# A change to a kernel

A Trainium2 kernel in raw Bass. Each change is traced through the code before it is run; then its result is given, and at the end why.

## The inputs

From the reference program:

~~~python
D_MODEL = 1024
BATCH = 1
SEQ = 256
DEPTH = 2
N_A = DEPTH // 2
N_B = DEPTH - N_A
FOX_HEADS = 16
FOX_HEAD_DIM = D_MODEL // FOX_HEADS
DIFF_HEADS = 8
DIFF_HEAD_DIM = D_MODEL // (2 * DIFF_HEADS)
DIFF_V_DIM = 2 * DIFF_HEAD_DIM
N_EXPERTS = 16
N_GROUPS = 4
EXPERTS_PER_GROUP = N_EXPERTS // N_GROUPS
TOP_K = 2
D_EXPERT = 512
Q_BLOCK = 128
DEEPNORM_ALPHA = (2 * DEPTH) ** 0.25
DEEPNORM_BETA = (8 * DEPTH) ** -0.25
LN_EPS = 1e-5
NEG_INF = -1e30
kernel_name = "yoco_fox_diffattn_grouped_moe_deepnorm_adaln"
_drawn_inputs = setup_inputs
def setup_inputs(seed: int = 0) -> dict:
    key = jax.random.key(seed)
    keys = jax.random.split(key, 32)
    f32 = jnp.float32
    D = D_MODEL
    kd = DIFF_HEADS * DIFF_HEAD_DIM
    def normal(i, shape, scale):
        return scale * jax.random.normal(keys[i], shape, f32)
    x = normal(0, (BATCH, SEQ, D), 1.0)
    c = normal(1, (BATCH, D), 1.0)
    ada_w = normal(2, (DEPTH, D, 6 * D), 0.5 * D ** -0.5)
    ada_b = normal(3, (DEPTH, 6 * D), 0.02)
    ln_attn_g = 1.0 + normal(4, (DEPTH, D), 0.02)
    ln_attn_b = normal(5, (DEPTH, D), 0.02)
    ln_ffn_g = 1.0 + normal(6, (DEPTH, D), 0.02)
    ln_ffn_b = normal(7, (DEPTH, D), 0.02)
    fox_w_in = jnp.concatenate([
        normal(8, (N_A, D, 2 * D), D ** -0.5),
        normal(9, (N_A, D, D), DEEPNORM_BETA * D ** -0.5),
        normal(10, (N_A, D, FOX_HEADS), D ** -0.5),
    ], axis=-1)
    fox_b_f = 3.0 + normal(11, (N_A, FOX_HEADS), 1.0)
    fox_w_o = normal(12, (N_A, D, D), DEEPNORM_BETA * D ** -0.5)
    kv_ada_w = normal(13, (D, 2 * D), 0.5 * D ** -0.5)
    kv_ada_b = normal(14, (2 * D,), 0.02)
    kv_w = jnp.concatenate([
        normal(15, (D, 2 * kd), D ** -0.5),
        normal(16, (D, DIFF_HEADS * DIFF_V_DIM), DEEPNORM_BETA * D ** -0.5),
    ], axis=-1)
    diff_w_q = normal(17, (N_B, D, 2 * kd), D ** -0.5)
    diff_lambda = normal(18, (N_B, 4, DIFF_HEAD_DIM), 0.1)
    diff_norm_g = 1.0 + normal(19, (N_B, DIFF_V_DIM), 0.02)
    diff_w_o = normal(20, (N_B, DIFF_HEADS * DIFF_V_DIM, D), DEEPNORM_BETA * D ** -0.5)
    router_w = normal(21, (D, N_EXPERTS), D ** -0.5)
    router_b = normal(22, (N_EXPERTS,), 0.01)
    moe_w_gate = normal(23, (DEPTH, N_EXPERTS, D, D_EXPERT), D ** -0.5)
    moe_w_up = normal(24, (DEPTH, N_EXPERTS, D, D_EXPERT), D ** -0.5)
    moe_w_down = normal(25, (DEPTH, N_EXPERTS, D_EXPERT, D), DEEPNORM_BETA * D_EXPERT ** -0.5)
    return {"x": x, "c": c, "ada_w": ada_w, "ada_b": ada_b,
            "ln_attn_g": ln_attn_g, "ln_attn_b": ln_attn_b, "ln_ffn_g": ln_ffn_g, "ln_ffn_b": ln_ffn_b,
            "fox_w_in": fox_w_in, "fox_b_f": fox_b_f, "fox_w_o": fox_w_o,
            "kv_ada_w": kv_ada_w, "kv_ada_b": kv_ada_b, "kv_w": kv_w,
            "diff_w_q": diff_w_q, "diff_lambda": diff_lambda, "diff_norm_g": diff_norm_g, "diff_w_o": diff_w_o,
            "router_w": router_w, "router_b": router_b,
            "moe_w_gate": moe_w_gate, "moe_w_up": moe_w_up, "moe_w_down": moe_w_down}
def setup_inputs(seed=0):
    import zlib
    import numpy as np
    out = dict(_drawn_inputs(seed))
    spreads = {}
    factors = {'kv_ada_b': 3.612, 'diff_norm_g': 8.0}
    for name, (base, spread) in spreads.items():
        noise = np.random.default_rng([zlib.crc32(name.encode()), seed]).standard_normal(out[name].shape)
        drawn = base * np.exp(spread * noise) if base else spread * noise
        out[name] = __import__('jax').numpy.asarray(drawn.astype(out[name].dtype))
    for name, factor in factors.items():
        out[name] = (out[name] * factor).astype(out[name].dtype)
    return out
~~~

## The kernel

This version passes the check below. Parts that the changes do not touch are left out, as marked.

~~~python
import math
from contextlib import ExitStack
import concourse.bass as bass
from concourse import mybir
ALU = mybir.AluOpType
ACT = mybir.ActivationFunctionType
AX = mybir.AxisListType
F32 = mybir.dt.float32
I32 = mybir.dt.int32
P = 128
RING = 6
CAP = 64
BIG = 1e30
FAR = 1e33
def build(nc, x, c, ada_w, ada_b, ln_attn_g, ln_attn_b, ln_ffn_g, ln_ffn_b, fox_w_in, fox_b_f, fox_w_o,
          kv_ada_w, kv_ada_b, kv_w, diff_w_q, diff_lambda, diff_norm_g, diff_w_o,
          router_w, router_b, moe_w_gate, moe_w_up, moe_w_down, out):
    DEPTH, D, _ = ada_w.shape
    S = x.shape[1]
    NE = router_w.shape[1]
# ... lines 21 to 24 left out
    NB = S // P
# ... lines 26 to 35 left out
    def ada_pieces(which, group):
        first = len(pieces)
        for b in range(4):
            col = 2048 * group + 512 * b
            pieces.append(ada_dram[which][:, col:col + 512].rearrange("(k p) n -> p k n", p=P))
        return first
    def col_pieces(w, lo, n):
        first = len(pieces)
        for b in range(n):
            pieces.append(w[:, lo + 512 * b:lo + 512 * b + 512].rearrange("(k p) n -> p k n", p=P))
        return first
# ... lines 47 to 58 stand in the diff
    N_KVV = col_pieces(kv_w, 1024, 2)
    N_WQ = col_pieces(diff_w_q[0], 0, 2)
    N_ADA[5] = ada_pieces(2, 1)
    N_ADA[6] = ada_pieces(2, 2)
    N_WO[1] = col_pieces(diff_w_o[0], 0, 2)
# ... lines 64 to 67 left out
    ROW = {}
    for l, g0 in ((0, 0), (1, 4)):
# ... lines 70 to 77 left out
    MODS = [(ROW["sc_a", 0], ROW["sh_a", 0]), (ROW["sc_f", 0], ROW["sh_f", 0]), (ROW["kv_sc"], ROW["kv_sh"]),
            (ROW["sc_a", 1], ROW["sh_a", 1]), (ROW["sc_f", 1], ROW["sh_f", 1])]
    with ExitStack() as ctx:
        def sb(name, shape, dt=F32):
            return ctx.enter_context(nc.sbuf_tensor(name, shape, dt))
        def sem(name):
            return ctx.enter_context(nc.semaphore(name))
        ring = sb("ring", [P, RING, 4096])
        xres = sb("xres", [P, NB, D])
        h = sb("h", [P, NB, D])
        hT = sb("hT", [P, KC, S])
        rows = sb("rows", [P, 11, 512])
        gbc = sb("gbc", [P, D])
        ident = sb("ident", [P, P])
        ones = sb("ones", [P, P])
        before = sb("before", [P, P])
        maskf = sb("maskf", [P, 3 * P])
        dist = sb("dist", [P, 3 * P])
        lane = sb("lane", [P, CAP])
# ... lines 97 to 102 stand in the diff
        rw = sb("rw", [P, KC, NE])
        rb = sb("rb", [P, NE])
# ... lines 105 to 113 left out
        rt = sb("rt", [P, 12, NB * NE])
# ... lines 115 to 117 left out
        pos = sb("pos", [P, NB, NE + 2])
        cnt = sb("cnt", [1, 6, NE])
        arena = sb("arena", [P, 11264])
        ps = ctx.enter_context(nc.psum_tensor("ps", [P, 8, 512], F32))
        taken = [0]
        def part(rowcount, *shape):
            n = math.prod(shape)
            a = arena[0:rowcount, taken[0]:taken[0] + n]
            taken[0] += n
            assert taken[0] <= 11264
            names = "abc"[:len(shape)]
            if len(shape) == 1:
                return a
# ... lines 131 to 136 stand in the diff
        oT = hT
        lg = part(P, 4, 3 * P)
# ... lines 139 to 145 left out
        taken[0] = lg_end - 4 * 3 * P
        fz = part(HF, 4, S)
        taken[0] = 0
# ... lines 149 to 155 left out
        pick = part(P, NB, 2 * CAP)
        put = part(P, NB, 2 * CAP)
        putT = part(P, S)
# ... lines 159 to 162 left out
        oxT = part(P, 4, 2 * CAP)
        osg = part(P, 4, CAP)
# ... lines 165 to 170 stand in the diff
        c_in = sem("c_in")
        small_in = sem("small_in")
        consts = sem("consts")
        csil = sem("csil")
        rows_zero = sem("rows_zero")
        rows_one = sem("rows_one")
        mod_row = sem("mod_row")
        fold_ch = sem("fold_ch")
        gate_mm = sem("gate_mm")
        fold_mm = sem("fold_mm")
        lnx_mm = sem("lnx_mm")
        y_mm = sem("y_mm")
# ... lines 183 to 189 stand in the diff
        f_steps = sem("f_steps")
# ... lines 191 to 209 left out
        x_ready = sem("x_ready")
        rt_mm = sem("rt_mm")
# ... lines 212 to 215 left out
        dch = sem("dch")
        pch = sem("pch")
        ach = sem("ach")
        picked = sem("picked")
# ... lines 220 to 229 left out
        y_ev = [sem("y_ev_a"), sem("y_ev_b")]
# ... lines 231 to 237 stand in the diff
        o_pos = sem("o_pos")
        stored = sem("stored")
        def slot(n):
            return n % RING
        def landed(eng, n, i=None):
            val = 16 * (n // RING + 1)
            eng.wait_ge(full[n % RING], val if i is None else i * 16 + val)
        def spent(eng, n, i=None):
            val = n // RING + 1
            eng.wait_ge(used[n % RING], val if i is None else i + val)
# ... lines 248 to 254 left out
        def turn_bank(m):
            return 4 if m == 3 else 0
        def wcols(n):
            return ring[:, slot(n), :].rearrange("p (k n) -> p k n", k=KC)
        def wdown(n):
# ... lines 260 to 266 stand in the diff
        def number_units():
# ... lines 268 to 309 left out
        def _(sp):
# ... lines 311 to 316 left out
            def expert_loads(l):
                n0 = N_MOE[l]
                with sp.Fori(0, PAIRS) as i:
                    for j in range(6):
# ... lines 321 to 324 left out
                        dst = (wcols, wcols, wdown)[j % 3](n0 + j)
# ... lines 326 to 339 left out
        def _(pool):
# ... lines 341 to 364 left out
            g.iota(lane[:, :], pattern=[[1, CAP]], base=0, channel_multiplier=0,
                   allow_small_or_imprecise_dtypes=True).then_inc(consts, 1)
            g.memset(mhalf[:, :], -0.5).then_inc(consts, 1)
            pool.wait_ge(consts, 9)
            def inv_std(norm):
                for b in range(NB):
                    u = 2 * norm + b
# ... lines 372 to 397 stand in the diff
                                      vec[l, :].rearrange("(j n) -> j n", j=2)).then_inc(small_in, 16)
            act.dma_start(rows[0:97:32, 3, :], kv_ada_b.rearrange("(j n) -> j n", j=4)).then_inc(small_in, 16)
            act.dma_start(wf[:, :, :], fox_w_in[0][:, 3 * D:3 * D + HF].rearrange("(k p) n -> p k n", p=P)).then_inc(small_in, 16)
            act.dma_start(bf[:, :], fox_b_f[0:1, :].rearrange("o n -> n o"), allow_slow_non_contiguous=True).then_inc(small_in, 16)
            act.dma_start(rw[:, :, :], router_w.rearrange("(k p) n -> p k n", p=P)).then_inc(small_in, 16)
            act.dma_start(rb[:, :], router_b.partition_broadcast(P)).then_inc(small_in, 16)
            act.dma_start(lamin[:, :, :], diff_lambda[0].partition_broadcast(P)).then_inc(small_in, 16)
# ... lines 405 to 416 stand in the diff
                unit_filled(act, u)
                if kind == "k":
                    cc = dst
                    link(a.activation(kT[0:64, 2 * cc, :], ps[0:64, u % 4, 0:S], ACT.Copy))
                    a.activation(kT[64:P, 2 * cc + 1, :], ps[64:P, u % 4, 0:S], ACT.Copy).then_inc(pj_ev[0], 1)
                elif kind == "q":
                    a.activation(dst, ps[:, u % 4, 0:S], ACT.Copy, scale=QSCALE).then_inc(pj_ev[0], 1)
# ... lines 424 to 438 left out
            def probs_out(T):
# ... lines 440 to 442 left out
                a.activation(pT[:, T % 2, :], ps[:, 2 + T % 2, 0:3 * P], ACT.Copy).then_inc(pt_ev, 1)
            def gate_out(norm):
# ... lines 445 to 450 stand in the diff
                    act.wait_ge(r_sum, u + 1)
                    a.activation(h[:, b, :], xres[:, b, :], ACT.Square, bias=st[:, 2 + b:3 + b],
                                 accum_out=st[:, 4 + b:5 + b]).then_inc(r_sq, 1)
            def router_exp(l):
                act.wait_ge(rt_dve, l + 1)
                a.activation(rt[:, 1, :], rt[:, 0, :], ACT.Exp).then_inc(rt_act, 1)
            def experts(l):
                n0 = N_MOE[l]
# ... lines 459 to 464 left out
                def overflow(i, j):
                    n = act.value_load(tabn[0:1, bass.ds(i * 2 + j, 1)], min_val=0, max_val=ROUNDS)
                    b = act.value_load(tabb[0:1, bass.ds(i * 2 + j, 1)], min_val=0, max_val=2 * NE * ROUNDS)
                    with act.If(n > 0):
                        with act.Fori(b, b + n) as g:
                            act.wait_ge(o_pe, g * 7 + 1)
                            a.activation(ox[:, :], ps[:, 6, :], ACT.Copy).then_inc(o_act, 1)
                            act.wait_ge(o_pe, g * 7 + 3)
                            a.activation(ox[:, :], ps[:, 6, :], ACT.Copy).then_inc(o_act, 1)
                            act.wait_ge(o_pe, g * 7 + 4)
# ... lines 475 to 480 stand in the diff
                turned_out(9 * l)
                with act.Fori(0, PAIRS) as i:
# ... lines 483 to 486 left out
                    a.activation(gu[:, 0, :], ps[:, 4, :], ACT.Copy).then_inc(gu_ev[0], 1)
# ... lines 488 to 514 left out
            gate_out(0)
# ... lines 516 to 521 stand in the diff
            turned(2)
# ... lines 523 to 544 left out
            for q in range(2):
                act.wait_ge(ot_mm, 2 * q + 1)
                a.activation(oT[:, 4 * q:4 * q + 2, :].rearrange("p a b -> p (a b)"), ps[:, 2 * q, :],
                             ACT.Copy, scale=normg[:, 0:1]).then_inc(ot_ev, 1)
            gate_out(2)
# ... lines 550 to 555 stand in the diff
        @block.vector
        def _(dve):
# ... lines 558 to 564 left out
            link(d.memset(ncum[:, :], 0.0))
# ... lines 566 to 574 stand in the diff
            d.tensor_scalar(normg[:, :], normg[:, :], 1.0 - LAM_INIT, None, ALU.mult).then_inc(normg_r, 1)
# ... lines 576 to 582 left out
            def mod_rows(gi):
                for j in range(4):
                    spent(dve, N_ADA[gi] + j)
                d.tensor_tensor(rows[:, gi, :], rows[:, gi, :], ps[:, 7, :], ALU.add).then_inc(mod_row, 1)
            def fold_rows(m):
                (cg, cj), (sg_, sj) = MODS[m]
                norm = (None, 0, 1, 1, 2)[m]
                lg_, _ = ROW["ln_" + "af"[norm % 2] + "_g", norm // 2]
                c = rows[32 * cj:32 * cj + 64, cg, :]
                sh = rows[32 * sj:32 * sj + 64, sg_, :]
# ... lines 593 to 598 stand in the diff
                f(d.tensor_tensor(t1, t0, c, ALU.mult))
                f(d.tensor_copy(u1, t1))
                f(d.tensor_tensor(sh, sh, u1, ALU.add))
                f(d.tensor_copy(t0, rows[0:64, lg_, :]))
                d.tensor_tensor(c, c, t0, ALU.mult).then_inc(folded, 1)
            def streamed(m):
                dve.wait_ge(fold_mm, m + 1)
                fac = ps[:, 4:6, :].rearrange("p a b -> p (a b)")
                add = ps[:, 6:8, :].rearrange("p a b -> p (a b)")
                for b in range(NB):
# ... lines 609 to 613 left out
                    d.tensor_tensor(h[:, b, :], h[:, b, :], add, ALU.add).then_inc(h_ready, 1)
            def turned(m):
# ... lines 616 to 622 stand in the diff
                unit_filled(dve, u)
# ... lines 624 to 627 left out
                elif kind == "q":
                    d.tensor_scalar(dst, ps[:, u % 4, 0:S], QSCALE, None, ALU.mult).then_inc(pj_ev[1], 1)
# ... lines 630 to 670 left out
            def y_ready(norm, b):
                if norm % 2 == 0 and b == 0:
                    dve.wait_ge(y_mm, norm // 2 + 1)
                elif norm % 2 == 0:
                    spent(dve, N_WO[norm // 2])
                    spent(dve, N_WO[norm // 2] + 1)
                else:
# ... lines 678 to 683 stand in the diff
            def gained(norm):
                dve.wait_ge(lnx_mm, norm + 1)
                lg_ = ps[:, 4:6, :].rearrange("p a b -> p (a b)")
                lb_ = ps[:, 6:8, :].rearrange("p a b -> p (a b)")
                for b in range(NB):
                    if norm == 3:
                        norm_block(3, b)
                    link(d.tensor_tensor(xres[:, b, :], xres[:, b, :], lg_, ALU.mult))
                    d.tensor_tensor(xres[:, b, :], xres[:, b, :], lb_, ALU.add).then_inc(x_ready, 1)
            def rank4(src, n, cmp, eq, dst):
# ... lines 694 to 697 left out
                link(d.tensor_tensor(eq, a4, b4, ALU.is_equal))
# ... lines 699 to 712 stand in the diff
                link(d.tensor_reduce(mxr, t3(2), AX.X, ALU.max))
                d.tensor_tensor(t3(0), t3(2), mxr.unsqueeze(2).broadcast_to([P, NB, NE]), ALU.subtract).then_inc(rt_dve, 1)
# ... lines 715 to 724 left out
                m1, x1, x2 = rg[:, 2, 0:8], rg[:, 3, 0:8], rg[:, 4, 0:8]
# ... lines 726 to 738 left out
                d.tensor_copy(rt[:, 7, :], rt[:, 6, :]).then_inc(rt_mask, 1)
                link(d.tensor_tensor(rt[:, 8, :], rt[:, 3, :], rt[:, 6, :], ALU.mult))
                link(d.tensor_reduce(st[:, 14:16], t3(8), AX.X, ALU.add))
                link(d.reciprocal(st[:, 14:16], st[:, 14:16]))
# ... lines 743 to 754 stand in the diff
                    link(d.tensor_tensor(cnt[:, 0, :], cnt[:, 0, :], cnt[:, 1, :], ALU.add))
# ... lines 756 to 759 left out
                link(d.tensor_copy(cnt[:, 5, 0:1], cnt[:, 3, NE - 1:NE]))
# ... lines 761 to 773 stand in the diff
                    for b in range(NB):
                        for j in range(2):
                            d.tensor_scalar(put[:, b, j * CAP:(j + 1) * CAP], lane[:, :],
                                            pos[:, b, bass.ds(i * 2 + j, 1)], gate[:, b, bass.ds(i * 2 + j, 1)],
                                            ALU.is_equal, ALU.mult).then_inc(putted, 1)
# ... lines 779 to 791 left out
                def overflow(i, j):
# ... lines 793 to 796 left out
                    with dve.If(n > 0):
                        with dve.Fori(b0, b0 + n) as g:
# ... lines 799 to 802 left out
                            for b in range(NB):
                                d.tensor_scalar(opick[:, b, :], lane[:, :], opos[:, j, b:b + 1], None,
                                                ALU.is_equal).then_inc(o_dve, 1)
                                d.tensor_scalar(oput[:, b, :], lane[:, :], opos[:, j, b:b + 1],
                                                gate[:, b, bass.ds(e, 1)], ALU.is_equal, ALU.mult).then_inc(o_dve, 1)
# ... lines 808 to 811 left out
                            d.tensor_tensor(osg[:, :, :], osg[:, :, :], gt[:, :, 0:CAP], ALU.mult).then_inc(o_dve, 1)
                            dve.wait_ge(o_dve, k + 7)
# ... lines 814 to 819 stand in the diff
                            dve.wait_ge(o_pe, g * 7 + 7)
# ... lines 821 to 824 left out
                with dve.Fori(0, PAIRS) as i:
# ... lines 826 to 838 left out
                    d.tensor_copy(putT[:, :], ps[:, 6, 0:S]).then_inc(tp_ev, 1)
                    spent(dve, n0 + 2, i)
# ... lines 841 to 855 stand in the diff
                        dve.wait_ge(pt_mm, t - 3)
# ... lines 857 to 859 left out
                if t >= 5 and t % 2:
                    pair = (t - 5) // 2
# ... lines 862 to 880 stand in the diff
            turned(2)
# ... lines 882 to 897 left out
            for t in range(HD + 4):
# ... lines 899 to 906 left out
                if t >= 4:
                    hd = t - 4
                    dve.wait_ge(o_pow, hd + 1)
                    for b in range(NB):
                        d.tensor_scalar(h[:, b, hd * P:(hd + 1) * P], ps[:, 4 + hd % 3, b * P:(b + 1) * P],
                                        ss[:, hd, 2, b:b + 1], None, ALU.mult).then_inc(o_ev, 1)
                if t in (3, 6):
                    mod_rows(5 if t == 3 else 6)
            for q in range(2):
# ... lines 916 to 929 stand in the diff
        @block.tensor
# ... lines 931 to 967 stand in the diff
                name, l = "af"[norm % 2], norm // 2
                spread(ROW["ln_" + name + "_g", l], 4)
                spread(ROW["ln_" + name + "_b", l], 6).then_inc(lnx_mm, 1)
            def turn_stream(m):
                for b in range(NB):
                    pe.wait_ge(h_ready, 2 * m + b + 1)
                    for k in range(KC):
# ... lines 975 to 982 stand in the diff
# ... lines 983 to 1007 left out
            def scores(H, chunk, half, head):
                bank = H % 2
# ... lines 1010 to 1013 left out
                first = head is None
# ... lines 1015 to 1026 left out
            def fox_values(hh):
                pair = hh // 2
                lo = 64 * (hh % 2)
                bank = 4 + pair % 2
# ... lines 1031 to 1037 left out
            def diff_values(hd):
                T = HF + hd
                bank = 4 + hd % 3
# ... lines 1041 to 1047 left out
            def out_product(l):
                n = N_WO[l]
                norm = 2 * l
# ... lines 1051 to 1053 left out
                for b in range(NB):
                    for s_ in range(2):
# ... lines 1056 to 1058 left out
                        if b == 0 and s_ == 1:
                            mm.then_inc(y_mm, 1)
                            pe.wait_ge(g_ev, 2 * (norm + 1))
                            spread_fold((1, None, 4)[norm])
                        if b == 1 and s_ == 0:
# ... lines 1064 to 1084 stand in the diff
                    pe.wait_ge(picked, (G + 1) * 4)
                    for q in range(2):
                        for b in range(NB):
                            mm = t.matmul(ps[:, 6 + q, :], pick[:, b, :], h[:, b, q * 512:q * 512 + 512],
                                          start=(b == 0), stop=(b == NB - 1))
                    mm.then_inc(ga_mm, 1)
# ... lines 1091 to 1116 left out
                def overflow(i, j):
                    n = pe.value_load(tabn[0:1, bass.ds(i * 2 + j, 1)], min_val=0, max_val=ROUNDS)
                    b = pe.value_load(tabb[0:1, bass.ds(i * 2 + j, 1)], min_val=0, max_val=2 * NE * ROUNDS)
# ... lines 1120 to 1127 stand in the diff
                                    mm = t.matmul(ps[q * CAP:(q + 1) * CAP, 6, :], opick[:, bb, :],
# ... lines 1129 to 1131 left out
                            for q in range(4):
# ... lines 1133 to 1138 stand in the diff
                            for q in range(4):
# ... lines 1140 to 1145 stand in the diff
                            mm.then_inc(o_pe, 1)
                            pe.wait_ge(o_act, g * 4 + 4)
# ... lines 1148 to 1164 stand in the diff
                    q = i + 8 * l
# ... lines 1166 to 1201 left out
                    down(1, lambda f: aT[:, 1, f * CAP:(f + 1) * CAP], 5).then_inc(used[slot(n0 + 5)], 1)
                pe.wait_ge(tp_ev, 8 * (l + 1) + 1)
                pe.wait_ge(y_ev[0], (8 * (l + 1) + 1) * 2)
                pe.wait_ge(y_ev[1], (8 * (l + 1) + 1) * 2)
# ... lines 1206 to 1221 stand in the diff
            for hh in range(HF + 3):
                if hh < HF:
                    scores(hh, hh // 2, hh % 2, hh)
                if 2 <= hh < HF + 2:
                    turn_probs(hh - 2, (hh - 2) % 4, 2 * (hh - 1))
# ... lines 1227 to 1238 stand in the diff
            turn_stream(2)
# ... lines 1240 to 1243 left out
            pe.wait_ge(h_ready, 2 * 4)
# ... lines 1245 to 1269 left out
                    mm.then_inc(ot_mm, 1)
# ... lines 1271 to 1277 stand in the diff
_INS = ["x", "c", "ada_w", "ada_b", "ln_attn_g", "ln_attn_b", "ln_ffn_g", "ln_ffn_b", "fox_w_in", "fox_b_f", "fox_w_o",
# ... lines 1279 to 1298 left out
~~~

## The check

Each version is built for the chip and then run in the instruction-level simulator with its race detector on. The run must end, and the outputs must be finite and agree with the reference within bounds. A version can fail by a data race, a semaphore race, a deadlock, NaN or inf, wrong values, a read of memory that it has not written, or a refusal by the build. The simulator fills memory that was never written with NaN and refuses most reads of bytes that still belong to an earlier tile. The race detector takes semaphore waits and drains, with what follows from them, as order. Queue order serves between TensorE's matmuls and transposes, except in the row-tile case below; on another engine it does not order a compute instruction's write after an earlier compute instruction's read, whatever the distance. It also counts as data races, when nothing orders them, two engines on one PSUM bank and 32-partition quadrant, reads included; two matmuls from different row tiles of one tiling mode into one bank and quadrant; and two Pool instructions in which different Q7 cores both read or both write the same 16 partitions, the cores being counted from each operand's start partition. A wait on an engine's compute instruction covers its earlier compute instructions. Most reads of SBUF or PSUM bytes last written under another tensor's name are refused, padding included.

## Change 1, to the kernel above

~~~diff
--- before.py
+++ after.py
@@ -47,12 +47,12 @@
     N_ADA = {}
     N_ADA[0] = ada_pieces(0, 0)
     N_FOXQK = col_pieces(fox_w_in[0], 0, 4)
+    N_ADA[1] = ada_pieces(0, 1)
     N_FOXV = col_pieces(fox_w_in[0], 2048, 2)
-    N_ADA[1] = ada_pieces(0, 1)
     N_ADA[2] = ada_pieces(0, 2)
-    N_WO = [col_pieces(fox_w_o[0], 0, 2), None]
     N_ADA[3] = ada_pieces(1, 0)
     N_ADA[4] = ada_pieces(2, 0)
+    N_WO = [col_pieces(fox_w_o[0], 0, 2), None]
     N_MOE = [len(pieces), None]
     pieces += [None] * (3 * NE)
     N_KVK = col_pieces(kv_w, 0, 2)
@@ -97,6 +97,7 @@
         tri4 = sb("tri4", [P, EG, EG])
         ccol = sb("ccol", [P, KC])
         csig = sb("csig", [P, KC])
+        strips = sb("strips", [P, 1])
         crep = sb("crep", [P, KC, 32])
         wf = sb("wf", [P, KC, HF])
         bf = sb("bf", [HF, 1])
@@ -131,6 +132,8 @@
             return a.rearrange(f"p ({' '.join(names)}) -> p {' '.join(names)}",
                                **{names[i]: shape[i] for i in range(1, len(shape))})
         qT = part(P, KC, S)
+        taken[0] = 0
+        parts = part(P, 4, 512)
         osq = part(P, NB, P)
         kT = part(P, 2 * KC, S)
         v = part(P, NB, D)
@@ -165,6 +168,8 @@
         oaT = part(P, 4 * CAP)
         oy = part(P, D)
         oputT = part(P, S)
+        lng = part(P, D)
+        lnb = oy
         full = [sem(f"full{i}") for i in range(RING)]
         used = [sem(f"used{i}") for i in range(RING)]
         x_in = sem("x_in")
@@ -183,7 +188,11 @@
         folded = sem("folded")
         h_ready = sem("h_ready")
         ht_mm = sem("ht_mm")
-        ht_ready = sem("ht_ready")
+        ht_ready = [sem("ht_ready_act"), sem("ht_ready_dve")]
+        bias0_in = sem("bias0_in")
+        bias0 = sem("bias0")
+        part_ev = [sem("part_ev_act"), sem("part_ev_dve")]
+        ln_ev = sem("ln_ev")
         pj_mm = sem("pj_mm")
         pj_ev = [sem("pj_ev_act"), sem("pj_ev_dve")]
         lam_r = sem("lam_r")
@@ -231,7 +240,6 @@
         tp_mm = sem("tp_mm")
         tp_ev = sem("tp_ev")
         sc_mm = sem("sc_mm")
-        z_mm = sem("z_mm")
         o_pe = sem("o_pe")
         o_act = sem("o_act")
         o_dve = sem("o_dve")
@@ -260,7 +268,7 @@
             return ring[:, slot(n), :].rearrange("p (k n) -> p k n", k=4)
         def sel(rowno):
             return ident[:, rowno:rowno + 1].broadcast_to([P, P])
-        SMALL = 21
+        SMALL = 20
         UNITS0 = 8 + 8 + 1 + 4
         GATE_UNIT = 16
         pj_done = {}
@@ -372,26 +380,32 @@
                     pool.wait_ge(r_sq, u + 1)
                     link(g.tensor_scalar(st[:, 6 + b:7 + b], st[:, 4 + b:5 + b], 1.0 / D, EPS, ALU.mult, ALU.add))
                     g.tensor_tensor(st[:, 8 + b:9 + b], st[:, 6 + b:7 + b], mhalf[:, 0:1], ALU.pow).then_inc(r_std, 1)
+            def gained(norm):
+                pool.wait_ge(ln_ev, 4 * (norm // 2 + 1))
+                for b in range(NB):
+                    link(g.tensor_tensor(xres[:, b, :], xres[:, b, :], lng, ALU.mult))
+                    g.tensor_tensor(xres[:, b, :], xres[:, b, :], lnb, ALU.add).then_inc(x_ready, 1)
             inv_std(0)
+            gained(0)
             inv_std(1)
             for hd in range(HD):
                 pool.wait_ge(o_rms, NB * (hd + 1))
                 link(g.tensor_scalar(ss[:, hd, 1, :], ss[:, hd, 0, :], 1.0 / P, EPS, ALU.mult, ALU.add))
                 g.tensor_tensor(ss[:, hd, 2, :], ss[:, hd, 1, :], mhalf[:, :], ALU.pow).then_inc(o_pow, 1)
             inv_std(2)
+            gained(2)
             inv_std(3)
         @block.scalar
         def _(act):
             a = nc.scalar
             link = Chain(act, ach)
             act.dma_start(ccol[:, :], c.rearrange("o (k p) -> p (o k)", p=P), allow_slow_non_contiguous=True).then_inc(c_in, 16)
-            for b in range(NB):
-                act.dma_start(xres[:, b, :], x[0, b * P:(b + 1) * P, :]).then_inc(x_in, 16)
             act.wait_ge(rows_zero, 1)
             for l, g0 in ((0, 0), (1, 4)):
                 for gi in range(3):
                     act.dma_start(rows[0:97:32, g0 + gi, :],
-                                  ada_b[l, 2048 * gi:2048 * gi + 2048].rearrange("(j n) -> j n", j=4)).then_inc(small_in, 16)
+                                  ada_b[l, 2048 * gi:2048 * gi + 2048].rearrange("(j n) -> j n", j=4)
+                                  ).then_inc(bias0_in if g0 + gi == 0 else small_in, 16)
                 for gi, (u, w) in enumerate(((ln_attn_g, ln_attn_b), (ln_ffn_g, ln_ffn_b))):
                     for hh, vec in enumerate((u, w)):
                         act.dma_start(rows[64 * hh:64 * hh + 33:32, 7 + 2 * l + gi, :],
@@ -405,12 +419,18 @@
             act.dma_start(normg[:, :], diff_norm_g.rearrange("o n -> n o"), allow_slow_non_contiguous=True).then_inc(small_in, 16)
             act.wait_ge(c_in, 16)
             a.activation(csig[:, :], ccol[:, :], ACT.Sigmoid).then_inc(csil, 1)
+            landed(act, N_ADA[0] + 1)
+            for b in range(NB):
+                act.dma_start(xres[:, b, :], x[0, b * P:(b + 1) * P, :]).then_inc(x_in, 16)
+            for j in (0, 2):
+                spent(act, N_ADA[0] + j)
+                a.activation(parts[:, j, :], ps[:, j, :], ACT.Copy).then_inc(part_ev[0], 1)
             def turned(m):
                 for b in range(NB):
                     act.wait_ge(ht_mm, NB * m + b + 1)
                     a.activation(hT[:, 0:4, b * P:(b + 1) * P],
                                  ps[:, turn_bank(m) + 2 * b, :].rearrange("p (k s) -> p k s", k=4),
-                                 ACT.Copy).then_inc(ht_ready, 1)
+                                 ACT.Copy).then_inc(ht_ready[0], 1)
             def unit_out(u, dst, kind):
                 if u % 2:
                     return
@@ -445,6 +465,11 @@
                 act.wait_ge(gate_mm, norm + 1)
                 for q in range(2):
                     a.activation(gbc[:, q * 512:q * 512 + 512], ps[:, 4 + q, :], ACT.Copy).then_inc(g_ev, 1)
+            def norm_out(norm):
+                act.wait_ge(lnx_mm, norm + 1)
+                for q in range(4):
+                    dst = (lng, lnb)[q // 2]
+                    a.activation(dst[:, q % 2 * 512:q % 2 * 512 + 512], ps[:, 4 + q, :], ACT.Copy).then_inc(ln_ev, 1)
             def squares(norm):
                 for b in range(NB):
                     u = 2 * norm + b
@@ -475,6 +500,7 @@
                             gt = ps[:, 7, :].rearrange("p (c s) -> p c s", c=4)
                             a.activation(osg[:, :, :], gt[:, :, 0:CAP], ACT.Sigmoid).then_inc(o_act, 1)
                             act.wait_ge(o_pe, g * 7 + 5)
+                            act.wait_ge(x_ready, NB * (2 * l + 1))
                             a.activation(oy[0:CAP, 0:512], ps[0:CAP, 6, :], ACT.Copy).then_inc(o_act, 1)
                 act.wait_ge(tab, l + 1)
                 tokens_out(9 * l)
@@ -516,6 +542,7 @@
             squares(0)
             turned(1)
             router_exp(0)
+            norm_out(0)
             gate_out(1)
             experts(0)
             squares(1)
@@ -550,6 +577,7 @@
             squares(2)
             turned(4)
             router_exp(1)
+            norm_out(2)
             gate_out(3)
             experts(1)
             squares(3)
@@ -566,9 +594,14 @@
             dve.wait_ge(csil, 1)
             link(d.tensor_tensor(csig[:, :], csig[:, :], ccol[:, :], ALU.mult))
             d.tensor_copy(crep[:, :, :], csig[:, :].unsqueeze(2).broadcast_to([P, KC, 32])).then_inc(csil, 1)
+            dve.wait_ge(bias0_in, 16)
+            d.tensor_scalar(rows[64:P, 0, :], rows[64:P, 0, :], 1.0, None, ALU.add).then_inc(bias0, 1)
+            dve.wait_ge(consts, 9)
+            d.tensor_reduce(strips[:, :], ident[:, 0:P:32], AX.X, ALU.add).then_inc(bias0, 1)
             dve.wait_ge(small_in, 16 * SMALL)
             for g0 in (0, 4):
-                link(d.tensor_scalar(rows[64:P, g0, :], rows[64:P, g0, :], 1.0, None, ALU.add))
+                if g0:
+                    link(d.tensor_scalar(rows[64:P, g0, :], rows[64:P, g0, :], 1.0, None, ALU.add))
                 link(d.tensor_scalar(rows[0:64, g0 + 1, :], rows[0:64, g0 + 1, :], 1.0, None, ALU.add))
                 link(d.tensor_scalar(rows[:, g0 + 2, :], rows[:, g0 + 2, :], 1.0, None, ALU.add))
             link(d.tensor_scalar(rows[64:P, 3, :], rows[64:P, 3, :], 1.0, None, ALU.add))
@@ -593,6 +626,7 @@
                 t0, t1 = fold[32 * cj:32 * cj + 64, 0, :], fold[32 * cj:32 * cj + 64, 1, :]
                 u1 = fold[32 * sj:32 * sj + 64, 1, :]
                 f = Fold
+                dve.wait_ge(mod_row, max(cg, sg_))
                 if m >= 2:
                     dve.wait_ge(folded, m - 1)
                 f(d.tensor_copy(t0, rows[64:P, lg_, :]))
@@ -616,7 +650,7 @@
                 for b in range(NB):
                     dve.wait_ge(ht_mm, NB * m + b + 1)
                     d.tensor_copy(hT[:, 4:8, b * P:(b + 1) * P],
-                                  ps[:, turn_bank(m) + 2 * b + 1, :].rearrange("p (k s) -> p k s", k=4)).then_inc(ht_ready, 1)
+                                  ps[:, turn_bank(m) + 2 * b + 1, :].rearrange("p (k s) -> p k s", k=4)).then_inc(ht_ready[1], 1)
             def unit_out(u, dst, kind):
                 if u % 2 == 0:
                     return
@@ -678,6 +712,8 @@
                     dve.wait_ge(sc_mm, 10 * (norm // 2) + 9 + b)
             def post_norm(norm):
                 dve.wait_ge(g_ev, 2 * (norm + 1))
+                if norm:
+                    dve.wait_ge(x_ready, NB * norm)
                 for b in range(NB):
                     y_ready(norm, b)
                     norm_sums(norm, b)
@@ -699,14 +735,20 @@
                 link(d.tensor_tensor(eq, eq, tri, ALU.mult))
                 link(d.tensor_tensor(cmp, cmp, eq, ALU.add))
                 link(d.tensor_reduce(dst, cmp, AX.X, ALU.add))
+            def pick_pair(i):
+                for b in range(NB):
+                    for j in range(2):
+                        d.tensor_scalar(pick[:, b, j * CAP:(j + 1) * CAP], lane[:, :],
+                                        pos[:, b, bass.ds(i * 2 + j, 1)], None, ALU.is_equal).then_inc(picked, 1)
+            def nothing_added():
+                link(d.memset(putT[:, :], 0.0))
+                link(d.memset(y[:, :], 0.0))
             def route(l):
                 def t3(k):
                     return rt[:, k, :].rearrange("p (b e) -> p b e", b=NB)
                 def t4(k):
                     return rt[:, k, :].rearrange("p (g e) -> p g e", e=EG)
-                link(d.memset(putT[:, :], 0.0))
-                link(d.memset(y[:, :], 0.0))
-                dve.wait_ge(rt_mm, 3 * l + 1)
+                dve.wait_ge(rt_mm, 2 * l + 1)
                 lgt = ps[:, 0, 0:NB * NE]
                 mxr = st[:, 10:12]
                 link(d.tensor_copy(rt[:, 2, :], lgt))
@@ -743,12 +785,12 @@
                 link(d.memset(gate[:, :, :], 0.0))
                 link(d.memset(pos[:, :, :], -1.0))
                 link(d.tensor_tensor(gate[:, :, 0:NE], t3(8), st[:, 14:16].unsqueeze(2).broadcast_to([P, NB, NE]), ALU.mult))
-                dve.wait_ge(rt_mm, 3 * l + 2)
-                link(d.scalar_tensor_tensor(out=rt[:, 9, :], in0=ps[:, 1, 0:NB * NE], scalar=1.0, in1=rt[:, 6, :],
+                dve.wait_ge(rt_mm, 2 * l + 2)
+                link(d.scalar_tensor_tensor(out=rt[:, 9, :], in0=ps[:, 0, NB * NE:2 * NB * NE], scalar=1.0, in1=rt[:, 6, :],
                                             op0=ALU.add, op1=ALU.mult))
                 link(d.tensor_scalar(pos[:, :, 0:NE], t3(9), -1.0, None, ALU.add))
-                dve.wait_ge(rt_mm, 3 * l + 3)
-                tot = ps[0:1, 2, 0:NE]
+                pick_pair(0)
+                tot = ps[0:1, 0, 2 * NB * NE:2 * NB * NE + NE]
                 link(d.tensor_scalar(cnt[:, 0, :], tot, float(CAP) + 0.5, None, ALU.is_gt))
                 for r in range(2, ROUNDS + 1):
                     link(d.tensor_scalar(cnt[:, 1, :], tot, r * float(CAP) + 0.5, None, ALU.is_gt))
@@ -761,13 +803,6 @@
                 link(d.tensor_copy(tabn[:, :], cnt[:, 0, :]))
                 d.tensor_copy(tabb[:, :], cnt[:, 4, :]).then_inc(tab, 1)
                 dve.wait_ge(tab, l + 1)
-            def pick_pair(i):
-                for b in range(NB):
-                    for j in range(2):
-                        d.tensor_scalar(pick[:, b, j * CAP:(j + 1) * CAP], lane[:, :],
-                                        pos[:, b, bass.ds(i * 2 + j, 1)], None, ALU.is_equal).then_inc(picked, 1)
-            def prepare_experts(l):
-                pick_pair(0)
             def experts(l):
                 n0 = N_MOE[l]
                 def put_pair(i):
@@ -814,6 +849,7 @@
                             d.tensor_tensor(oaT.rearrange("p (c s) -> p c s", c=4), osg[:, :, :],
                                             gt[:, :, CAP:2 * CAP], ALU.mult).then_inc(o_dve, 1)
                             dve.wait_ge(o_pe, g * 7 + 5)
+                            dve.wait_ge(x_ready, NB * (2 * l + 1))
                             d.tensor_copy(oy[0:CAP, 512:D], ps[CAP:P, 6, :]).then_inc(o_dve, 1)
                             dve.wait_ge(o_pe, g * 7 + 6)
                             d.tensor_copy(oputT[0:CAP, :], ps[0:CAP, 7, 0:S]).then_inc(o_dve, 1)
@@ -841,15 +877,19 @@
                     d.tensor_copy(y[0:CAP, 512:D], ps[CAP:P, 4, :]).then_inc(y_ev[0], 1)
                     spent(dve, n0 + 5, i)
                     d.tensor_copy(y[CAP:P, 512:D], ps[CAP:P, 5, :]).then_inc(y_ev[1], 1)
-            mod_rows(0)
+            for j in (1, 3):
+                spent(dve, N_ADA[0] + j)
+                d.tensor_copy(parts[:, j, :], ps[:, j, :]).then_inc(part_ev[1], 1)
             dve.wait_ge(x_in, 16 * NB)
             streamed(0)
             turned(0)
             for (u, kind, dst) in proj_units(0):
                 if u == GATE_UNIT:
+                    mod_rows(1)
                     forget_gate()
                 else:
                     unit_out(u, dst, kind)
+            mod_rows(2)
             for t in range(HF + 5):
                 if t < HF:
                     if t >= 4:
@@ -862,19 +902,15 @@
                     dve.wait_ge(pv_mm, 2 * pair + 2)
                     d.tensor_copy(oT[:, pair, :], ps[:, 4 + pair % 2, 0:S]).then_inc(o_ev, 1)
                 if t in (5, 11):
-                    mod_rows(1 if t == 5 else 2)
+                    mod_rows(3 if t == 5 else 4)
+            nothing_added()
             dve.wait_ge(gate_mm, 1)
-            fold_rows(1)
+            for m in (1, 2, 3):
+                fold_rows(m)
             post_norm(0)
             streamed(1)
             turned(1)
-            gained(0)
             route(0)
-            mod_rows(3)
-            mod_rows(4)
-            prepare_experts(0)
-            fold_rows(2)
-            fold_rows(3)
             experts(0)
             post_norm(1)
             streamed(2)
@@ -916,14 +952,13 @@
                 dve.wait_ge(ot_mm, 2 * q + 2)
                 d.tensor_scalar(oT[:, 4 * q + 2:4 * q + 4, :].rearrange("p a b -> p (a b)"), ps[:, 2 * q + 1, :],
                                 normg[:, 0:1], None, ALU.mult).then_inc(ot_ev, 1)
+            nothing_added()
             dve.wait_ge(gate_mm, 3)
             fold_rows(4)
             post_norm(2)
             streamed(4)
             turned(4)
-            gained(2)
             route(1)
-            prepare_experts(1)
             experts(1)
             post_norm(3)
             gained(3)
@@ -931,37 +966,54 @@
         def _(pe):
             t = nc.tensor
             def mod_product(gi):
-                if gi == 0:
-                    pe.wait_ge(csil, 2)
                 n = N_ADA[gi]
                 for j in range(4):
                     landed(pe, n + j)
-                if gi >= 1:
-                    pe.wait_ge(mod_row, gi)
-                if gi == 3:
-                    pe.wait_ge(x_ready, NB)
+                if gi == 1:
+                    pe.wait_ge(h_ready, 2)
+                else:
+                    pe.wait_ge(mod_row, gi - 1)
                 if gi == 5:
-                    pe.wait_ge(ht_ready, 4 * 4)
+                    stream_turned(3)
                 for k in range(KC):
                     for j in range(4):
                         mm = t.matmul(ps[32 * j:32 * j + 32, 7, :], crep[:, k, :], wcols(n + j)[:, k, :],
                                       start=(k == 0), stop=(k == KC - 1))
                         if k == KC - 1:
                             mm.then_inc(used[slot(n + j)], 1)
+            def first_modulation():
+                pe.wait_ge(consts, 9)
+                pe.wait_ge(bias0, 2)
+                (cg, cj), (sg_, sj) = MODS[0]
+                bank = {}
+                for first, j0 in ((4, cj), (6, sj)):
+                    for q in range(2):
+                        bank[j0 + q] = first + q
+                        t.matmul(ps[:, first + q, :], sel(32 * (j0 + q)), rows[:, 0, :], start=True, stop=False)
+                pe.wait_ge(csil, 2)
+                for j in range(4):
+                    n = N_ADA[0] + j
+                    landed(pe, n)
+                    for k in range(2):
+                        for strip in range(4):
+                            mm = t.matmul(ps[32 * strip:32 * strip + 32, j, :], crep[:, 2 * strip + k, :],
+                                          wcols(n)[:, 2 * strip + k, :], start=(k == 0), stop=(k == 1))
+                    mm.then_inc(used[slot(n)], 1)
+                for j in range(4):
+                    pe.wait_ge(part_ev[j % 2], j // 2 + 1)
+                    mm = t.matmul(ps[:, bank[j], :], strips[:, :].broadcast_to([P, P]), parts[:, j, :],
+                                  start=False, stop=True)
+                mm.then_inc(fold_mm, 1)
             def spread(row, bank):
                 gi, j = row
                 for q in range(2):
                     mm = t.matmul(ps[:, bank + q, :], sel(32 * (j + q)), rows[:, gi, :], start=True, stop=True)
                 return mm
             def spread_gate(norm):
-                pe.wait_ge(mod_row, (3, 4, 7, 7)[norm])
+                pe.wait_ge(mod_row, ROW["g_" + "af"[norm % 2], norm // 2][0])
                 spread(ROW["g_" + "af"[norm % 2], norm // 2], 4).then_inc(gate_mm, 1)
             def spread_fold(m):
-                if m == 0:
-                    pe.wait_ge(consts, 9)
-                    pe.wait_ge(mod_row, 1)
-                else:
-                    pe.wait_ge(folded, m)
+                pe.wait_ge(folded, m)
                 spread(MODS[m][0], 4)
                 spread(MODS[m][1], 6).then_inc(fold_mm, 1)
             def spread_norm(norm):
@@ -975,8 +1027,9 @@
                         o = (k % 4) * P
                         mm = t.transpose(ps[:, turn_bank(m) + 2 * b + k // 4, o:o + P], h[:, b, k * P:(k + 1) * P], ident[:, :])
                     mm.then_inc(ht_mm, 1)
-            def stream_turned(m):
-                pe.wait_ge(ht_ready, 4 * (m + 1))
+            def stream_turned(m, b=NB - 1):
+                for s_ in range(2):
+                    pe.wait_ge(ht_ready[s_], NB * m + b + 1)
             def unit_free(u):
                 if u >= 4 and u - UNITS0 not in (0, 1, 2, 3):
                     if u - 4 == GATE_UNIT:
@@ -1064,21 +1117,26 @@
                             mm.then_inc(used[slot(n)], 1)
                 mm.then_inc(used[slot(n + 1)], 1)
             def route(l):
+                m = (1, 4)[l]
                 for b in range(NB):
+                    stream_turned(m, b)
                     for k in range(KC):
                         mm = t.matmul(ps[:, 0, b * NE:(b + 1) * NE], hT[:, k, b * P:(b + 1) * P], rw[:, k, :],
                                       start=(k == 0), stop=(k == KC - 1))
                 mm.then_inc(rt_mm, 1)
                 spread_norm(2 * l)
-                if l == 0:
-                    mod_product(3)
+                for bank in (1, 2, 3):
+                    t.matmul(ps[:, bank, :], ones[:, :], y[:, 0:512], start=True, stop=True)
+                pe.wait_ge(ln_ev, 4 * (l + 1))
+                spread_gate(2 * l + 1)
                 pe.wait_ge(rt_mask, l + 1)
                 m0, m1 = rt[:, 7, 0:NE], rt[:, 7, NE:2 * NE]
-                t.matmul(ps[:, 1, 0:NE], before[:, :], m0, start=True, stop=True)
-                t.matmul(ps[:, 1, NE:2 * NE], ones[:, :], m0, start=True, stop=False)
-                t.matmul(ps[:, 1, NE:2 * NE], before[:, :], m1, start=False, stop=True).then_inc(rt_mm, 1)
-                t.matmul(ps[:, 2, 0:NE], ones[:, :], m0, start=True, stop=False)
-                t.matmul(ps[:, 2, 0:NE], ones[:, :], m1, start=False, stop=True).then_inc(rt_mm, 1)
+                ra, rb_, tt = (ps[:, 0, o:o + NE] for o in (NB * NE, (NB + 1) * NE, 2 * NB * NE))
+                t.matmul(ra, before[:, :], m0, start=True, stop=True)
+                t.matmul(rb_, ones[:, :], m0, start=True, stop=False)
+                t.matmul(rb_, before[:, :], m1, start=False, stop=True)
+                t.matmul(tt, ones[:, :], m0, start=True, stop=False)
+                t.matmul(tt, ones[:, :], m1, start=False, stop=True).then_inc(rt_mm, 1)
             def experts(l):
                 n0 = N_MOE[l]
                 def gather(G):
@@ -1120,8 +1178,6 @@
                     with pe.If(n > 0):
                         with pe.Fori(b, b + n) as g:
                             k = g * 13
-                            for w in range(3):
-                                landed(pe, n0 + 3 * j + w, i)
                             pe.wait_ge(o_dve, k + 5)
                             for q in range(2):
                                 for bb in range(NB):
@@ -1133,6 +1189,8 @@
                                 mm = t.transpose(ps[:, 7, q * P:(q + 1) * P], ox[:, q * P:(q + 1) * P], ident[:, :])
                             mm.then_inc(o_pe, 1)
                             pe.wait_ge(o_dve, k + 6)
+                            landed(pe, n0 + 3 * j, i)
+                            landed(pe, n0 + 3 * j + 1, i)
                             gate_up(j, i, lambda kk: oxT[:, kk % 4, (kk // 4) * CAP:(kk // 4 + 1) * CAP],
                                     6, range(KC), False).then_inc(o_pe, 1)
                             pe.wait_ge(o_act, g * 4 + 2)
@@ -1140,6 +1198,7 @@
                                 mm = t.transpose(ps[:, 7, q * P:(q + 1) * P], ox[:, q * P:(q + 1) * P], ident[:, :])
                             mm.then_inc(o_pe, 1)
                             pe.wait_ge(o_dve, k + 8)
+                            landed(pe, n0 + 3 * j + 2, i)
                             down(j, lambda f: oaT[:, f * CAP:(f + 1) * CAP], 6).then_inc(o_pe, 1)
                             for bb in range(NB):
                                 mm = t.transpose(ps[0:CAP, 7, bb * P:(bb + 1) * P], oput[:, bb, :], ident[:, :])
@@ -1148,17 +1207,9 @@
                             pe.wait_ge(o_dve, k + 10)
                             add_back(lambda bb: oputT[0:CAP, bb * P:(bb + 1) * P],
                                      lambda q: oy[0:CAP, q * 512:q * 512 + 512]).then_inc(o_pe, 1)
-                if l == 0:
-                    mod_product(4)
-                else:
-                    pe.wait_ge(x_ready, NB * 3)
-                spread_gate(2 * l + 1)
+                gather(9 * l)
                 pe.wait_ge(tab, l + 1)
-                for bank in range(4):
-                    t.matmul(ps[:, bank, :], ones[:, :], y[:, 0:512], start=True, stop=True)
-                if l == 0:
-                    pe.wait_ge(mod_row, 5)
-                gather(9 * l)
+                t.matmul(ps[:, 0, :], ones[:, :], y[:, 0:512], start=True, stop=True)
                 turn_tokens(9 * l)
                 pe.wait_ge(g_ev, 2 * (2 * l + 2))
                 with pe.Fori(0, PAIRS) as i:
@@ -1206,16 +1257,17 @@
                 for b in range(NB):
                     add_back(lambda b: putT[:, b * P:(b + 1) * P],
                              lambda qq: y[:, qq * 512:qq * 512 + 512], (b,)).then_inc(sc_mm, 1)
-            mod_product(0)
-            spread_fold(0)
+            first_modulation()
             turn_stream(0)
             stream_turned(0)
             u = turned_units(0, N_FOXQK, 4)
+            mod_product(1)
             unit_free(u)
             for k in range(KC):
                 mm = t.matmul(ps[0:HF, 0, 0:S], wf[:, k, :], hT[:, k, :], start=(k == 0), stop=(k == KC - 1))
             mm.then_inc(pj_mm, 1)
             natural_units(u + 1, N_FOXV, 2)
+            mod_product(2)
             pe.wait_ge(pj_ev[0], pj_even(UNITS0))
             pe.wait_ge(pj_ev[1], pj_odd(UNITS0))
             pe.wait_ge(f_steps, 1)
@@ -1227,12 +1279,11 @@
                 if hh >= 3:
                     fox_values(hh - 3)
                 if hh in (4, 10):
-                    mod_product(1 if hh == 4 else 2)
+                    mod_product(3 if hh == 4 else 4)
             pe.wait_ge(o_ev, HD)
             pe.wait_ge(pt_ev, HF)
             out_product(0)
             turn_stream(1)
-            stream_turned(1)
             route(0)
             experts(0)
             spread_fold(2)
@@ -1271,7 +1322,6 @@
             pe.wait_ge(ot_ev, 4)
             out_product(1)
             turn_stream(4)
-            stream_turned(4)
             route(1)
             experts(1)
             spread_norm(3)
~~~

### Trace

1. Hunks in order.
- Piece order: N_ADA[1] moves before FOXV, N_WO after N_ADA[4].
- Buffers: new `strips` [P,1]; `parts` shares arena columns 0..2047 with `qT`; `lng` is a new part; `lnb = oy`.
- Semaphores: `ht_ready` becomes a pair; `bias0_in`, `bias0`, `part_ev`, `ln_ev` are new; `z_mm` is gone; SMALL goes from 21 to 20.
- Pool: `gained(0)` and `gained(2)`.
- ACT: x DMAs move behind piece 1; copies of banks 0 and 2 to `parts`; `norm_out`; an `x_ready` wait before `oy`.
- DVE: early bias add, `strips`, copies of banks 1 and 3, `mod_rows` and `fold_rows` moved, `nothing_added` split from route, `pick_pair(0)` inside route, rank results in bank 0.
- PE: `first_modulation`, new `mod_product` waits, per-block `stream_turned`, bank-zeroing matmuls moved, gather before `tab`, `landed` moved in overflow.

2. Ring. The pieces are ADA0 0-3, FOXQK 4-7, ADA1 8-11, FOXV 12-13, ADA2 14-17, ADA3 18-21, ADA4 22-25, WO 26-27, MOE from 28. PE consumes first_modulation, QK, mod 1, V, mod 2, mod 3 at hh=4, mod 4 at hh=10, then WO. The orders agree, and four pieces fit in six slots. N_MOE[0] is 28 as before, so the loop values hold.

3. Is `rows[:, 0, :]` ready for the first bias matmul? Its DMA raises `bias0_in` alone. DVE waits 16, adds 1.0 to rows 64:P and raises `bias0`. After `consts` 9 it reduces ident columns 0, 32, 64, 96 into `strips`, making `bias0` 2. PE waits `bias0` 2. One DMA moved off `small_in`, so 20 is right. The later loop skips g0=0, so 1.0 is not added twice and nothing rewrites group 0 under PE.

4. Arithmetic of `first_modulation`. The +1 falls on rows 64:P, so cj=2 and sj=0. Then bank[2]=4, bank[3]=5, bank[0]=6, bank[1]=7, which matches `fac` in 4:6 and `add` in 6:8. For piece j, strip s takes k = 2s and 2s+1 into partitions 32s..32s+31 of bank j. Strips 0 to 3 cover k 0..7 once. Each strip starts at its k=0 in its own quadrant, and the PSUM page of the Trainium skill makes zero regions per bank and quadrant, so no start clears another strip's bits. `strips` picks partitions 0, 32, 64, 96 and sums them. The bias group in banks 4-7 stays open while only banks 0-3 are started, so start=False adds to it.

5. Ordering there. The `used` increment sits on strip 3, k=1, the last matmul of bank j. ACT waits `used[0]` and `used[2]`, DVE `used[1]` and `used[3]`. PE waits part_ev[0] 1, part_ev[1] 1, part_ev[0] 2, part_ev[1] 2. After those, `turn_stream(0)` may overwrite banks 0-3. `qT` is first written after a later `pj_mm`, which follows PE's reads of `parts`.

6. Could ACT's `landed` wait block? It needs full[1] at 16, and piece 1 depends on nothing ACT does afterwards. Piece 7 reuses that semaphore only after PE has spent piece 1.

7. Bank 7. `mod_product(1)` waits `h_ready` 2, after both adds of `streamed(0)` have read banks 6-7. `mod_rows(1)` at unit 16 makes `mod_row` 1, which `mod_product(2)` awaits. `mod_rows(2)` precedes the head loop, so hh=4 finds 2; t=5 gives 3 for hh=10. `mod_product(5)` needs 4 plus `stream_turned(3)`, as turn_bank(3)=4 reaches bank 7. With mod_rows(0) gone, the count equals gi. `spread_gate` waiting for its ROW group thus waits for that row; the ROW lines are left out, but the piece layout gives 1, 2, 5, 6.

8. A spread reads all 128 partitions of a group: can a fold modify them meanwhile? fold_rows(1) changes groups 1 and 2 after `gate_mm` 1, when `spread_gate(0)` has read group 1. fold_rows(2) and (3) change groups 3 and 4, unread by PE until `folded` 2 and 3. `spread_gate(1)` on group 2 follows PE's wait for `folded` 1. fold_rows(4) follows `gate_mm` 3. The scratch `fold` is protected for m=2, 3 by `folded` m-1.

9. Early `nothing_added`: is anything still reading `y` or `putT` bytes? In layer 0, t=19 waits `pv_mm` 16, the last head's values, covering PE's attention reads. In layer 1 DVE has waited `ot_mm` 4 and every `o_pow`. PE reads `y` in route after `h_ready`, which follows the linked memsets.

10. Route, l=0. Block 0 waits both `ht_ready` at 3, block 1 at 4; for m=4 they are 9 and 10. Block 0's logits enter bank 0 after ACT's copy of bank 0; block 1's tokens are in banks 2 and 3. Zeroing 1-3 follows both blocks. `spread_norm` fills 4-7, whose fac/add reads ended before `h_ready` 4. `ln_ev` 4 means ACT has read all four banks, before `spread_gate` writes 4-5 and gather writes 6-7.

11. Bank 0 columns: logits 0:32, ra 32:48, rb_ 48:64, tt 64:80. A start clears bits but keeps data, and each group ends before the next starts. `rt_mask` orders these writes after DVE's logits copy. `rt_mm` rises twice per layer: waits 1, 2, then 3, 4. DVE reads 32:64 and 64:80. PE zeroes bank 0 only after `tab`, past the reads of `tot`. Do banks 1-3 stay zero meanwhile? Only 0 and 4-7 are written.

12. Gather. `pick_pair(0)` follows the linked `pos` write and raises `picked` by 4, the threshold gather(0) needs. Removing `prepare_experts` keeps nine calls a layer. ACT takes router_exp, norm_out, gate_out; PE's `ln_ev` wait needs only `lnx_mm` and the softmax exchange, so no cycle forms.

13. Pool `gained`. All operands are SBUF, legal for Pool. `lng` and `lnb` are fully written by four ACT copies. `link` orders the in-place pair, and each core keeps its own 16 partitions. `xres` was last read for `h` before `lnx_mm`. DVE touches it again in post_norm(1) after `x_ready` 2, and in post_norm(3) after 6. Pool and DVE increments of `x_ready` alternate behind those waits. Overflow waits 2 or 6 before writing `oy`, so `lnb` survives until read. Layer-1 attention writes over `lng` come after post_norm(1).

14. Overflow's `landed` waits now stand directly before gate_up and down, their first uses. `strips` costs four bytes of data; the SBUF and arena totals cannot be formed from the printed parts. Whether an unseen line uses `z_mm` or the old `ht_ready` is not shown.

15. No printed line yields a fault. The riskiest new access is Pool's read of `lnb`, which shares bytes with `oy`; `wait_ge(x_ready, NB * (2 * l + 1))` closes it on both writers. The next is bank 0 shared by logits and ranks, closed by `rt_mask` and `tab`. The forecast is a pass, with the remaining risk in unseen lines.

Verdict before the run: it passes the check (chance of passing: 84 in 100).

### Result

The version passed the check.

## Why change 1 passed

A near version failed with a data race:

~~~text
PsumBankConflict: PSUM bank conflict (core 0): DVE READ(ps) and the earlier PE WRITE(ps) both use PSUM bank 0, partitions 0-31, and nothing orders them: the earlier instruction is PE instruction #564 and engine DVE is only synchronized with PE instructions through #562.
Prior Instruction I-3206 :  PE Matmult out=[dt.float32@ps_set+64:[[4096, 128], [1, 16]]] in=[dt.float32@rt_set+240:[[384, 128], [1, 16]], dt.float32@ones_set:[[128, 128], [1, 128]]] start_tensor_calc=False stop_tensor_calc=True tile_size=(128, 128) tile_position=(0, 0)  update:S[rt_mm]++1
[cut]
~~~

From that version to this one (the hunks that bear on the fault; 2 others are left out):

~~~diff
--- before.py
+++ after.py
@@ -748,5 +749,5 @@
                 def t4(k):
                     return rt[:, k, :].rearrange("p (g e) -> p g e", e=EG)
-                dve.wait_ge(rt_mm, 3 * l + 1)
+                dve.wait_ge(rt_mm, 2 * l + 1)
                 lgt = ps[:, 0, 0:NB * NE]
                 mxr = st[:, 10:12]
@@ -785,10 +786,9 @@
                 link(d.memset(pos[:, :, :], -1.0))
                 link(d.tensor_tensor(gate[:, :, 0:NE], t3(8), st[:, 14:16].unsqueeze(2).broadcast_to([P, NB, NE]), ALU.mult))
-                dve.wait_ge(rt_mm, 3 * l + 2)
+                dve.wait_ge(rt_mm, 2 * l + 2)
                 link(d.scalar_tensor_tensor(out=rt[:, 9, :], in0=ps[:, 0, NB * NE:2 * NB * NE], scalar=1.0, in1=rt[:, 6, :],
                                             op0=ALU.add, op1=ALU.mult))
                 link(d.tensor_scalar(pos[:, :, 0:NE], t3(9), -1.0, None, ALU.add))
                 pick_pair(0)
-                dve.wait_ge(rt_mm, 3 * l + 3)
                 tot = ps[0:1, 0, 2 * NB * NE:2 * NB * NE + NE]
                 link(d.tensor_scalar(cnt[:, 0, :], tot, float(CAP) + 0.5, None, ALU.is_gt))
@@ -1134,5 +1135,5 @@
                 t.matmul(ra, before[:, :], m0, start=True, stop=True)
                 t.matmul(rb_, ones[:, :], m0, start=True, stop=False)
-                t.matmul(rb_, before[:, :], m1, start=False, stop=True).then_inc(rt_mm, 1)
+                t.matmul(rb_, before[:, :], m1, start=False, stop=True)
                 t.matmul(tt, ones[:, :], m0, start=True, stop=False)
                 t.matmul(tt, ones[:, :], m1, start=False, stop=True).then_inc(rt_mm, 1)
~~~

Moving the ranks and totals from banks 1 and 2 into bank 0 puts all three in one bank. The risk is DVE reading `ps[:, 0, NB * NE:2 * NB * NE]` while PE still writes the totals `tt` there. The columns are disjoint, but the check counts two engines on one bank and quadrant, and the PSUM page says guard by bank and quadrant, not address.

The near version raised `rt_mm` on the last `rb_` matmul and again on the last `tt` matmul. After `dve.wait_ge(rt_mm, 3 * l + 2)` DVE was ordered only behind the former. The message fits. Its PE write starts at `ps_set+64`, column 2 * NB * NE, takes `rt_set+240`, which is m1 (7 * 32 + 16), and carries `update:S[rt_mm]++1`, so it is the last `tt` matmul, #564. DVE was synchronized through #562, two earlier, the last `rb_` matmul. The message does not name the DVE instruction; likely it is the `scalar_tensor_tensor`.

The passing version drops the first of those increments. `t.matmul(tt, ones[:, :], m1, start=False, stop=True).then_inc(rt_mm, 1)` alone raises `rt_mm` to 2 * l + 2, so DVE reads the ranks and totals in bank 0 only after all five matmuls. In the kernel before the change the totals had bank 2, with their own wait. Both versions' chip behaviour is not run.

The trace in hindsight. The forecast was right. Step 11 decided it, but only in part: it noted two `rt_mm` rises per layer with waits 1, 2, then 3, 4, and closed bank 0 with `rt_mask` and `tab`. It never said that the rank read could meet the totals' write, nor that the increment on the last `tt` matmul prevents this. The ROW groups in step 7 and the nine calls a layer in step 12 rested partly on left-out lines. The pass settles for the check the doubts of step 14 about space and about unseen uses of `z_mm` or the old `ht_ready`.

To carry over. When matmul results that had separate PSUM banks are packed into one, check that the reader's wait covers every matmul into that bank and quadrant that is not itself held behind the read, as `rt_mask` and `tab` hold the later ones here, not only the one that produces the columns being read.
